# A change to a kernel

A Trainium2 kernel in raw Bass. Each change is traced through the code before it is run; then its result is given, and at the end why.

## The inputs

From the reference program:

~~~python
D_MODEL = 1024
BATCH = 1
SEQ = 256
DEPTH = 2
GRID_W = 64
NA_HEADS = 8
NA_HEAD_DIM = 64
NA_WIDTH = NA_HEADS * NA_HEAD_DIM
NA_WIN_R = 8
NA_WIN_C = 16
DA_HEADS = 4
DA_HEAD_DIM = 64
DA_V_DIM = 2 * DA_HEAD_DIM
DA_WIDTH = DA_HEADS * DA_V_DIM
MIX_WIDTH = NA_WIDTH + DA_WIDTH
IN_COLS = 4 * NA_WIDTH + 4 * DA_WIDTH
Q_BLOCK = 128
T5_BUCKETS = 32
T5_MAX_EXACT = 8
T5_MAX_DIST = 128
NORM_EPS = 1e-6
SUBLN_EPS = 1e-5
N_A_LAYERS = DEPTH // 2
N_B_LAYERS = DEPTH - N_A_LAYERS
POOL_WINDOWS = (2, 4, 8, 16)
N_POOL_GROUPS = len(POOL_WINDOWS)
POOL_GROUP = D_MODEL // N_POOL_GROUPS
HEAD_DIM = 128
N_HEADS = D_MODEL // HEAD_DIM
MOBA_BLOCK = 256
MOBA_TOPK = 3
Q_CHUNK = 64
D_FF = ((8 * D_MODEL // 3 + 255) // 256) * 256
ROPE_THETA = 10000.0
EPS = 1e-6
N_SUBLAYERS = 3
N_MOD = 3 * N_SUBLAYERS
MACARON_WEIGHT = 0.5
_drawn_inputs = setup_inputs
def setup_inputs(seed=0):
    out = dict(first_inputs(seed))
    for name, value in second_inputs(seed + 1).items():
        if name != "x":
            out[name + "_2"] = value
    return out
def setup_inputs(seed=0):
    import zlib
    import numpy as np
    out = dict(_drawn_inputs(seed))
    spreads = {}
    factors = {'norm_g': 5.13,
     'na_rpb': 4.675,
     'subln_g': 8.0,
     'final_g': 4.998,
     'kv_norm_2': 5.571,
     'k_norm_2': 8.0,
     'q_norm_2': 8.0}
    for name, (base, spread) in spreads.items():
        noise = np.random.default_rng([zlib.crc32(name.encode()), seed]).standard_normal(out[name].shape)
        drawn = base * np.exp(spread * noise) if base else spread * noise
        out[name] = __import__('jax').numpy.asarray(drawn.astype(out[name].dtype))
    for name, factor in factors.items():
        out[name] = (out[name] * factor).astype(out[name].dtype)
    return out
~~~

## The kernel

This version passes the check below. Parts that the changes do not touch are left out, as marked.

~~~python
import math
from contextlib import ExitStack
import numpy as np
import concourse.bass as bass
from concourse import mybir
ALU = mybir.AluOpType
ACT = mybir.ActivationFunctionType
AX = mybir.AxisListType
F32 = mybir.dt.float32
F32R = mybir.dt.float32r
P = 128
D = 1024
T = 256
NT = T // P
KC = D // P
DEPTH = 2
# ... lines 17 to 28 stand in the diff
NEG = -1e30
N_VEC = 20
FOLDS = ((0, 1), (2, 3, 4, 5), (6, 7), (8, 9, 10), (11, 12, 13), (14, 15, 16), (17, 18), (19,))
QUAD = 32
QUIET = (("pool", ("up", 0, 1)), ("kv", ("up", 1, 0)))
ADA_RING = 4
# ... lines 35 to 52 left out
IN_GROUPS = (("q", "b"), ("k", "b"), ("v", "b"), ("q", "a"), ("k", "a"), ("v", "a"), ("g", "b"), ("g", "a"))
class Signals:
    def __init__(self, ctx, nc, known):
        self.ctx, self.nc, self.known = ctx, nc, known
        self.sems, self.count, self.seen = {}, {}, {}
    def sem(self, kind):
        if kind not in self.sems:
            self.sems[kind] = self.ctx.enter_context(self.nc.semaphore(kind))
        return self.sems[kind]
    def inc(self, kind, *key):
        self.count[kind] = self.count.get(kind, 0) + 1
        assert (kind, key) not in self.seen, (kind, key)
        self.seen[kind, key] = self.count[kind]
        return self.sem(kind), 1
    def same(self, kind, key, other, other_key):
        self.seen[kind, key] = (other, self.seen[other, other_key])
    def at(self, kind, *key):
        assert not self.known or (kind, key) in self.known, (kind, key)
        value = self.known.get((kind, key), 1)
        if isinstance(value, tuple):
            kind, value = value
        return self.sem(kind), value
# ... lines 75 to 95 left out
        column_groups(("up", layer, i), ffn_in[layer, i],
                      [((g * GC, (g + 1) * GC), (DFF + g * GC, DFF + (g + 1) * GC)) for g in range(NG)])
        row_pairs(("down", layer, i), ffn_out[layer, i])
    for layer in range(DEPTH):
# ... lines 100 to 127 left out
def program(nc, known, x_in, w_in, w_out, ffn_in, ffn_out, pool_w, w_kv, w_q, w_o, ada_w, kv_ada_w,
# ... lines 129 to 134 left out
    HALF_SLOTS = KC // 2
# ... lines 136 to 138 left out
    for layer in range(DEPTH):
# ... lines 140 to 167 left out
        for layer in range(DEPTH):
# ... lines 169 to 174 left out
    with ExitStack() as ctx:
        S = Signals(ctx, nc, known.get("signals", {}))
        job_bank, acc_bank = Banks(known.get("jobs", {})), Banks(known.get("accs", {}))
        def sb(name, shape, dt=F32, where=None):
# ... lines 179 to 192 left out
        ident = sb("ident", [P, P])
# ... lines 194 to 200 left out
        stat = sb("stat", [P, 64])
# ... lines 202 to 209 left out
        ffn_act = hn[:, 1, :].rearrange("p (r t c) -> p r t c", r=2, t=NT)
        with ExitStack() as one:
            qT = {b: sb(f"q{b}T", [P, 4, T], where=one) for b in "ab"}
            kT = {b: sb(f"k{b}T", [P, 4, T], where=one) for b in "ab"}
            vv = {b: sb(f"v{b}", [P, NT, 512], where=one) for b in "ab"}
            gg = {b: sb(f"g{b}", [P, NT, 512], where=one) for b in "ab"}
            lg1 = sb("lg1", [P, 2, NT, T], where=one)
            pr1 = sb("pr1", [P, 4, NT, T], where=one)
            pT1 = sb("pT1", [P, 2, NT, T], where=one)
            bias1 = sb("bias1", [P, BIASES, NT, T], where=one)
# ... lines 220 to 243 left out
        raw_in = [ctx.enter_context(nc.semaphore(f"raw_in{i}")) for i in range(RAW)]
        ada_in = [ctx.enter_context(nc.semaphore(f"ada_in{i}")) for i in range(ADA_RING)]
        bias_in = [ctx.enter_context(nc.semaphore(f"bias_in{i}")) for i in range(BIASES)]
        x_in_sem = [ctx.enter_context(nc.semaphore(f"x_loaded{t}")) for t in range(NT)]
# ... lines 248 to 251 left out
        row_out = {name: ctx.enter_context(nc.semaphore(f"row_out{i}")) for i, name in enumerate(ROWS)}
        row_in = {name: ctx.enter_context(nc.semaphore(f"row_in{i}")) for i, name in enumerate((*ROWS, "final"))}
        stores = [name for steps in ROW_STORES.values() for name in steps.values()]
        half_in = ctx.enter_context(nc.semaphore("first_half_loaded"))
        first_in = ctx.enter_context(nc.semaphore("first_constants_loaded"))
        const_in = ctx.enter_context(nc.semaphore("constants_loaded"))
        late_in = ctx.enter_context(nc.semaphore("late_constants_loaded"))
        mask_in = ctx.enter_context(nc.semaphore("mask_loaded"))
        out_sem = ctx.enter_context(nc.semaphore("out_stored"))
        first_consts = [(ident[:], identity), (gcols[:], norm_cols)]
        consts = [(bcols[:], ada_b_cols),
# ... lines 263 to 268 stand in the diff
            return stat[:, i:i + n]
        NORMS = {"a0": (0, None), "a1": (1, None), "f00": (3, (0, 1)), "pool": (4, (3, 4)),
                 "f01": (5, (6, 7)), "kv": (9, (9, 10)), "f10": (6, (11, 12)), "moba": (7, (14, 15)),
                 "f11": (8, (17, 18))}
        pool_units = set()
        for layer in range(DEPTH):
# ... lines 275 to 306 left out
        def na_stat(h):
            return 4 + 4 * (h % 4)
# ... lines 309 to 315 left out
        def da_stat(h, m):
            return 20 + 4 * (2 * (h % 2) + m)
# ... lines 318 to 329 left out
        def _(sp):
            sp.dma_start(x[:, 0, :], x_in[0:P, :]).then_inc(x_in_sem[0], 16)
            for u in range(NU):
# ... lines 333 to 335 left out
                into = raw[:, u % RAW, :].rearrange("p (k n) -> p k n", k=parts[0].shape[1])
# ... lines 337 to 350 left out
                for j in ada_at(u - 1):
                    if j >= ADA_RING:
                        sp.wait_ge(*S.at("ada_used", j - ADA_RING))
                    part, pair = divmod(j, HALF_SLOTS)
                    w, col = vec_src[part // 2]
                    col += 512 * (part % 2)
                    rows = w[2 * pair * P:(2 * pair + 2) * P, col:col + 512].rearrange("(k p) n -> p k n", p=P)
# ... lines 358 to 371 left out
        def _(pool):
# ... lines 373 to 400 left out
            def rope_keys(g):
                pool.wait_ge(*S.at("kv_copied", g))
                pool.wait_ge(*S.at("trig_ready"))
                for t in range(NT):
                    src = qk[:, t, g * 512:(g + 1) * 512].rearrange("p (h d) -> p h d", d=DH)
# ... lines 406 to 492 left out
        def _(act):
# ... lines 494 to 518 left out
            def stage_second(name, t, scale, shift, part, kind="xT_done"):
# ... lines 520 to 522 left out
                for k in (2 * part, 2 * part + 1):
                    kk = 4 + k
                    block_ = bank(b)[:, k * P:(k + 1) * P]
                    ins = act.activation(block_, block_, ACT.Identity, scale=scale[:, kk:kk + 1],
                                         bias=shift[:, kk:kk + 1] if shift is not None else 0.0)
# ... lines 528 to 539 left out
            def norm(name, last, front=norm_front):
# ... lines 541 to 552 left out
                stat, scaled = front(name, 1)
# ... lines 554 to 557 left out
            def copy_pT(into, b, width, *key):
                act.wait_ge(*S.at("pT_done", *key))
                act.activation(into, bank(b)[:, 0:width], ACT.Copy).then_inc(*S.inc("pT_ready", *key))
            def row_store(name):
# ... lines 562 to 565 left out
                act.activation(mod_lines[:, i % 2, :], bank(job_bank["row", name])[0:KC, 0:P], ACT.Copy).then_inc(
                    *S.inc("row_copied", name))
                act.wait_ge(*S.at("row_copied", name))
                act.dma_start(row_of[name].rearrange("o (k p) -> (o k) p", p=P), mod_lines[:, i % 2, :]).then_inc(
                    row_out[name], 16)
# ... lines 571 to 587 stand in the diff
            act.activation(ccol[:, 1, 0:1], minus_half[:, 0:1], ACT.Exp).then_inc(*S.inc("tables_loaded"))
            def encoder_work(layer, s):
                for what, i in short_work(layer, s):
                    if what == "da_pT":
# ... lines 592 to 600 stand in the diff
                        if i:
                            act.wait_ge(*S.at("sub_squares", layer, i - 1))
                        act.activation(hn[:, :, 512 + i * P:512 + (i + 1) * P],
                                       bank(b)[:, 0:NT * P].rearrange("p (t c) -> p t c", t=NT), ACT.Copy)
# ... lines 605 to 608 left out
                    elif what == "yT":
                        for part in range(2):
                            stage_second(("y", layer), i, subc[:, layer, :], None, part, "yT_done")
                        high_part(("y", layer), i, 1, "yT_done")
                    elif what == "na_scores":
# ... lines 614 to 626 stand in the diff
                act.activation(w_hi[:, 0, 0:UNIT // 2], raw[:, 0, 0:UNIT // 2], ACT.Copy).then_inc(
                    *S.inc("first_hi_ready"))
                act.wait_ge(raw_in[0], 16)
                act.activation(w_hi[:, 0, UNIT // 2:UNIT], raw[:, 0, UNIT // 2:UNIT], ACT.Copy).then_inc(
# ... lines 631 to 642 left out
                for t in range(NT):
                    act.wait_ge(x_in_sem[t], 16)
                    act.activation(hn[:, t, :], x[:, t, :], ACT.Square, accum_out=st(t)).then_inc(
# ... lines 646 to 648 left out
            for layer in range(DEPTH):
# ... lines 650 to 654 left out
                if layer == 0:
# ... lines 656 to 658 left out
                    act.activation(lamt[:, :, 2:4], lamt[:, :, 0:2], ACT.Exp).then_inc(*S.inc("lambda_exp"))
                    load_bias(0)
                    load_bias(1)
                for s in range(32):
                    for g in range(8):
                        if s == group_end(g):
                            what, kind = IN_GROUPS[g]
# ... lines 666 to 669 left out
                            def evacuate(into, fn=ACT.Copy, at=0, scale=1.0):
                                if layer:
                                    return act.activation(into, ps[:, b:b + 2, :], fn, scale=scale)
                                for t in range(NT):
                                    ins = act.activation(into[:, t, :], bank(b + t), fn, scale=st(at + t))
                                return ins
                            if what in "qk":
                                if g:
# ... lines 678 to 684 stand in the diff
                    if column_fill(s):
                        fill(u0 + column_fill(s))
                if layer == DEPTH - 1:
                    act.dma_start(row[:], final_row.broadcast_to([P, D])).then_inc(row_in["final"], 16)
# ... lines 689 to 695 left out
            def final_front(name, t):
                def stat():
                    final_stat(name, t)
                def scaled():
                    act.wait_ge(*S.at("x_ready", "f00", t))
                    act.wait_ge(*S.at("rsqrt_ready", "f00", t))
                    act.activation(hn[:, t, :], hn[:, t, :], ACT.Copy, scale=st(2 + t)).then_inc(
# ... lines 703 to 706 left out
            def final_stat(name, t):
                act.wait_ge(*S.at("x_ready", "fin", t))
                if t:
                    act.wait_ge(*S.at("squares_ready", "f00", 0))
                act.activation(squares_of_x, x[:, t, :], ACT.Square, accum_out=st(t)).then_inc(
# ... lines 712 to 715 left out
            def copy_kT(s):
                if s in K_T:
                    g = K_T[s]
                    for pair in range(2):
                        act.wait_ge(*S.at("kT_done", g, pair))
                        b = job_bank["kT", g, pair]
                        h0 = 4 * g + 2 * pair
                        act.activation(kvT[:, h0:h0 + 2, :].rearrange("p h c -> p (h c)"), bank(b), ACT.Copy).then_inc(
                            *S.inc("kT_ready", g, pair))
            def ffn(layer, i):
                name = ("up", layer, i)
                u0 = first[name]
                def high_act(g):
                    act.wait_ge(*S.at("actT_done", name, g))
                    b = job_bank["actT", name, g]
                    act.activation(a_hi[:, 2 * g:2 * g + 2, :].rearrange("p k c -> p (k c)"), bank(b),
                                   ACT.Copy).then_inc(*S.inc("a_hi_ready", name, g))
                for s in range(4 * NG):
                    for g in range(NG):
                        if s == group_end(g):
                            act.wait_ge(*S.at("acc_done", name, g, 1))
                            if g:
                                act.wait_ge(*S.at("act_ready", name, g - 1))
                            b = acc_bank[(*name, g)]
                            act.activation(ffn_tanh, ps[:, b:b + 2, 0:GC], ACT.Tanh, scale=0.5).then_inc(
# ... lines 741 to 746 stand in the diff
                        row_store(ROW_STORES[name][s])
                    if name == ("up", 0, 0) and s in (38, 42):
                        row_load(ROW_STORES[name][s - 6], pool_rows[:, (s - 38) // 4, :])
# ... lines 750 to 763 left out
            def pooled_high_half(t, half):
                b = job_bank["mix", t, half]
                act.wait_ge(*S.at("mix_done", t, half))
                act.activation(h_hi[:, 4 * half:4 * half + 4, t * P:(t + 1) * P],
                               bank(b).rearrange("p (k c) -> p k c", k=4), ACT.Copy).then_inc(
# ... lines 769 to 791 left out
            for s in range(16):
# ... lines 793 to 798 left out
                for g in [g for g in range(4) if group_end(g) == s]:
                    act.wait_ge(*S.at("acc_done", "kv", g, 1))
                    b = acc_bank["kv", g]
                    into = (qk if g < 2 else kvv)[:, :, (g % 2) * 512:(g % 2) * 512 + 512]
# ... lines 803 to 829 left out
            def mb_exps(t, c, heads=range(4)):
                rs = mb_stat(t, c)
# ... lines 832 to 885 left out
        def _(dve):
# ... lines 887 to 935 left out
            def ada(j):
                part, pair = divmod(j, HALF_SLOTS)
                dve.wait_ge(ada_in[j % ADA_RING], 16 * (j // ADA_RING + 1))
                acc = bank(ADA_BANK)
                for i in range(2):
                    k = 2 * pair + i
                    src, c = ada_raw[:, j % ADA_RING, i, :], ccol[:, 2, k:k + 1]
# ... lines 943 to 945 left out
                    into = ada_acc[:] if k == KC - 1 else acc
# ... lines 947 to 991 left out
            def stage_first(name, t, scale, shift, kind="xT_done"):
                b = job_bank[kind, name, t, 0]
                dve.wait_ge(*S.at(kind, name, t, 0))
                both = bank(b).rearrange("p (k c) -> p k c", k=4)
# ... lines 996 to 1045 left out
            def first_norm():
# ... lines 1047 to 1070 left out
                dve.tensor_scalar(st(0, NT), st(0, NT), 1.0 / D, EPS, ALU.mult, ALU.add).then_inc(
                    *S.inc("mean_ready", "a0"))
                lows(4)
                dve.wait_ge(*S.at("rsqrt_ready", "a0"))
                dve.tensor_scalar(st(2, NT), st(0, NT), 0.5, None, ALU.mult).then_inc(*S.inc("half_root_ready"))
# ... lines 1076 to 1088 stand in the diff
                for layer in range(DEPTH):
                    link(dve.tensor_tensor(lamr[:, layer, 0:4:2, :], lamr[:, layer, 0:4:2, :],
                                           lamr[:, layer, 1:4:2, :], ALU.mult))
                for layer in range(DEPTH):
                    ins = dve.tensor_reduce(lamt[:, layer, 0:2], lamr[:, layer, 0:4:2, :], AX.X, ALU.add)
# ... lines 1094 to 1109 left out
            def rotary_factors():
                for t in range(NT):
                    dve.wait_ge(*S.at("x_ready", "f01", t))
# ... lines 1113 to 1144 left out
            def encoder_work(layer, s):
                for what, h in short_work(layer, s):
                    if what == "ada_reduce":
                        reduce_vectors(h)
                    elif what == "qkT":
                        q_or_k, kind = IN_GROUPS[h]
                        into = (qT if q_or_k == "q" else kT)[kind]
# ... lines 1152 to 1160 stand in the diff
                            bias_wait(n)
                            if h:
# ... lines 1163 to 1169 stand in the diff
                        for m in range(2):
                            if h:
# ... lines 1172 to 1178 stand in the diff
                        dve.wait_ge(*S.at("exp_ready", "da", layer, h, 0))
                        dve.wait_ge(*S.at("exp_ready", "da", layer, h, 1))
                        link(dve.reciprocal(st(r1, 2), st(r1, 2)))
                        link(dve.scalar_tensor_tensor(out=st(r1, 2), in0=st(r1, 2), scalar=lamt[:, layer, 4:5],
                                                      in1=st(r0, 2), op0=ALU.mult, op1=ALU.mult))
# ... lines 1184 to 1187 left out
                        dve.reciprocal(st(52 + NT * h, NT), st(r0, NT)).then_inc(*S.inc("diff_ready", layer, h))
                    elif what == "na_out":
                        r = stat[:, na_stat(2 * h):na_stat(2 * h) + 8].rearrange("p (j c) -> p c j", c=4)[:, 0:NT, :]
                        dve.wait_ge(*S.at("exp_ready", "na", layer, 2 * h + 1))
                        link(dve.reciprocal(r, r))
                        dve.wait_ge(*S.at("out_done", "na", layer, h))
                        b = job_bank["out", "na", layer, h]
                        pair = hn[:, :, h * 2 * DH_NA:(h + 1) * 2 * DH_NA].rearrange("p t (j d) -> p t j d", j=2)
                        dve.tensor_tensor(pair, bank(b)[:, 0:NT * P].rearrange("p (t j d) -> p t j d", t=NT, j=2),
                                          r.unsqueeze(3).broadcast_to([P, NT, 2, DH_NA]), ALU.mult).then_inc(
                            *S.inc("y_ready", "na", layer, h))
                    elif what == "sub_mean":
                        dve.wait_ge(*S.at("sub_squares", layer, HEADS_DA - 1))
                        dve.tensor_scalar(st(44, NT * HEADS_DA), st(44, NT * HEADS_DA), 1.0 / DV_DA, SUB_EPS,
                                          ALU.mult, ALU.add).then_inc(*S.inc("mean_ready", "sub", layer))
# ... lines 1203 to 1257 left out
                dve.tensor_scalar(x[:, t, :], hn[:, t, :], st(t), None, ALU.mult).then_inc(*S.inc("x_ready", "f00", t))
            def ffn(layer, i):
# ... lines 1260 to 1268 left out
                def gate(g):
# ... lines 1270 to 1275 left out
                    dve.tensor_tensor(ffn_act[:, g % 2], ps[:, b:b + 2, GC:2 * GC], ffn_gate, ALU.mult).then_inc(
# ... lines 1277 to 1296 left out
                d = first["down", layer, i]
                fill(d + 2)
                low_act(NG - 1)
# ... lines 1300 to 1305 stand in the diff
            def gate01(t):
                dve.wait_ge(*S.at("acc_done", ("pool",), t))
                both = bank(acc_bank[("pool",), t], 2)
                dve.wait_ge(row_in["pool"], 16)
                dve.tensor_tensor(both, both, pool_gate, ALU.mult).then_inc(*S.inc("gated01", t))
            def add01(t):
                dve.wait_ge(*S.at("gated01", t))
                dve.tensor_tensor(x[:, t, :], bank(acc_bank[("pool",), t], 2), x[:, t, :], ALU.add).then_inc(
                    *S.inc("x_ready", "f01", t))
            def modulate_half(t, half):
# ... lines 1316 to 1322 left out
                dve.tensor_tensor(hn[:, t, c], hn[:, t, c], pool_rows[:, 1, c], ALU.add).then_inc(
# ... lines 1324 to 1361 left out
            def rope_views(t, c):
                src = bank(acc_bank["q", c] + t).rearrange("p (h d) -> p h d", d=DH)
# ... lines 1364 to 1422 left out
            def mb_logits(t, c, heads=range(4)):
                rs = mb_stat(t, c)
# ... lines 1425 to 1440 left out
            def mb_out(t, c):
                rs = mb_stat(t, c)
# ... lines 1443 to 1503 left out
        def _(pe):
            uses, last_job = [], {b: None for b in JOB_BANKS}
            def job(kind, key, freed):
                b = next(iter(last_job))
                before = last_job.pop(b)
                if before:
                    pe.wait_ge(*S.at(*before))
                last_job[b] = freed
                job_bank[(kind, *key)] = b
                return b
# ... lines 1514 to 1619 left out
            def transpose_half(name, t, half, event, waits=()):
                lhs_wait(waits)
                b = job(event, (name, t, half), ("h_lo_ready", name, t, half))
                src = {"f01": x_hat01, "a0": x}.get(name, hn)
# ... lines 1624 to 1632 left out
            def mix_part(half, to, of):
# ... lines 1634 to 1640 left out
                if of == to:
                    ins.then_inc(*S.inc("mix_done", to, half))
# ... lines 1643 to 1653 left out
            def encoder_work(layer, s):
                for what, h in short_work(layer, s):
                    if what == "ada":
                        fold_sums(h)
                    elif what == "qkT":
                        pe.wait_ge(*S.at("qk_staged", layer, h))
                        for pair in range(2):
                            b = job("qkT", (layer, h, pair), ("qkT_half" if pair == 0 else "qkT_ready", layer, h))
                            for c in range(2):
                                for t in range(NT):
                                    col = (2 * pair + c) * P
# ... lines 1665 to 1710 stand in the diff
                        pe.wait_ge(*S.at("v_ready", layer, "b"))
                        pe.wait_ge(*S.at("pT_ready", *key))
                        b = job("out", key, ("sub_squares", layer, h))
                        for t in range(NT):
                            for c in range(NT):
                                ins = pe.matmul(bank(b)[:, t * P:(t + 1) * P], pT1[:, h % 2, c, t * P:(t + 1) * P],
# ... lines 1717 to 1727 left out
            for layer in range(DEPTH):
# ... lines 1729 to 1739 left out
                def freed(g):
                    what, kind = IN_GROUPS[g]
# ... lines 1742 to 1759 left out
            def keys_T(s):
                if s in K_T:
# ... lines 1762 to 1764 left out
                    for pair in range(2):
                        b = job("kT", (g, pair), ("kT_ready", g, pair))
                        for c in range(2):
                            for t in range(NT):
                                col = g * 512 + (2 * pair + c) * P
                                ins = pe.transpose(bank(b)[:, c * T + t * P:c * T + (t + 1) * P],
                                                   rot[:, t, col:col + P], ident[:])
                        ins.then_inc(*S.inc("kT_done", g, pair))
            def ffn(layer, i, norm_name, gate_vec, after_name):
                name, down = ("up", layer, i), ("down", layer, i)
                def actT(g):
                    pe.wait_ge(*S.at("act_ready", name, g))
# ... lines 1777 to 1784 stand in the diff
                    b = job("row", (row_name,), ("row_copied", row_name))
                    pe.transpose(bank(b)[0:KC, 0:P], mods[:, ROWS[row_name], :], ident[:]).then_inc(
                        *S.inc("row_turned", row_name))
# ... lines 1788 to 1914 left out
            o_half(2, 1)
            del last_job[ADA_BANK]
            norm_T("f11", 0)
# ... lines 1918 to 1923 stand in the diff
    start = np.clip(c - WIN_C // 2, 0, GRID_W - WIN_C)
    dr = r[None, :] - r[:, None] + WIN_R - 1
    dc = c[None, :] - c[:, None] + WIN_C - 1
    inside = (c[None, :] >= start[:, None]) & (c[None, :] < start[:, None] + WIN_C)
    assert rows <= WIN_R
    return dr, np.clip(dc, 0, 2 * WIN_C - 2), inside
def t5_index():
    rel = np.arange(T)[None, :] - np.arange(T)[:, None]
    a = np.abs(rel)
    af = np.maximum(a, 1).astype(np.float32)
    large = 8 + (np.log(af / np.float32(8)) / np.float32(math.log(128 / 8)) * np.float32(8)).astype(np.int32)
    return np.where(rel > 0, 16, 0) + np.where(a < 8, a, np.minimum(large, 15))
# ... lines 1936 to 1944 left out
def kernel(**inputs):
    import concourse.bacc as bacc
    from concourse.bass_utils import run_bass_kernel_spmd
    def get(name):
        return np.ascontiguousarray(np.asarray(inputs[name]))
    def cols(a):
        return np.moveaxis(a.reshape(*a.shape[:-1], KC, P), -1, 0)
    def tiles(a):
# ... lines 1953 to 1964 stand in the diff
        "norm_cols": cols(np.concatenate([get("norm_g"), get("final_g")[None], get("norm_g_2").reshape(6, D),
# ... lines 1966 to 1973 stand in the diff
        "qk_rows": np.broadcast_to(np.stack([get("q_norm_2")[0], get("k_norm_2")]), (P, 2, DH)),
        "pool_cols": cols(get("pool_scale_2")[0]),
        "rope": tiles(np.stack([np.cos(angle), np.sin(angle)]).astype(f32).transpose(1, 0, 2).reshape(T, DH))
        .reshape(P, NT, 2, DH // 2),
        "causal": np.concatenate([np.where(np.arange(n)[None, :] <= np.arange(P)[:, None] + n - P, f32(0), f32(NEG))
                                  for n in (P, T)], axis=1).astype(f32),
# ... lines 1980 to 1993 left out
~~~

## The check

Each version is built for the chip and then run in the instruction-level simulator with its race detector on. The run must end, and the outputs must be finite and agree with the reference within bounds. A version can fail by a data race, a semaphore race, a deadlock, NaN or inf, wrong values, a read of memory that it has not written, or a refusal by the build. The simulator fills memory that was never written with NaN and refuses most reads of bytes that still belong to an earlier tile.

## Change 1, to the kernel above

~~~diff
--- before.py
+++ after.py
@@ -17,12 +17,15 @@
 HEADS_NA, DH_NA = 8, 64
 HEADS_DA, DV_DA = 4, 128
 GRID_W, WIN_R, WIN_C = 64, 8, 16
+GRID_R = T // GRID_W
+QB = 64
 DFF = 2816
 GC = 256
 NG = DFF // GC
 NH, DH = 8, 128
 UNIT = 2048
 LOW_PIECE = 512
+X_AWAY, X_BACK = 13, 25
 RAW, RING = 6, 4
 BIASES = 2
 EPS, SUB_EPS = 1e-6, 1e-5
@@ -263,6 +266,17 @@
                   (ccol[:, 0, :], c_cols), (subc[:], sub_cols), (poolc[:], pool_cols),
                   (lamr[:], lam_rows), (qk_norm[:], qk_rows), (trig[:], rope)]
         N_FIRST, N_CONST = 16 * len(first_consts), 16 * len(consts)
+        x_rows = nc.dram_tensor("x_rows", (T, D), F32, kind="Internal").ap()
+        x_away = ctx.enter_context(nc.semaphore("x_away"))
+        x_back = ctx.enter_context(nc.semaphore("x_back"))
+        def grid_row(r):
+            return x[r % 2 * GRID_W:(r % 2 + 1) * GRID_W, r // 2, :]
+        k_mix = kT["b"]
+        v_mix = qT["b"].rearrange("p k c -> p (k c)").rearrange("p (m c) -> p m c", m=2)
+        K_NEAR = [(kT["a"], 0), (k_mix, 0), (k_mix, P), (kT["a"], P)]
+        V_NEAR = [vv["a"][:, 0, :], v_mix[:, 0, :], v_mix[:, 1, :], vv["a"][:, 1, :]]
+        def near_bias(i):
+            return bias1[:, i % BIASES].rearrange("p t k -> p (t k)")[:, 0:NT * P].rearrange("p (t k) -> p t k", t=NT)
         def bank(b, n=1):
             return ps[:, b:b + n, :].rearrange("p b c -> p (b c)")
         def st(i, n=1):
@@ -571,17 +585,17 @@
             def row_load(name, into=row):
                 act.wait_ge(row_out[name], 16)
                 act.dma_start(into[:], row_of[name].broadcast_to([P, D])).then_inc(row_in[name], 16)
-            def exps(s, w, rs, *key):
+            def exps(s, w, rs, n, *key):
                 for t in range(NT):
-                    ins = act.activation(pr1[:, w, t, :], lg1[:, s, t, :], ACT.Exp, bias=st(rs + 2 + t), scale=-1.0,
+                    ins = act.activation(pr1[:, w, t, 0:n], lg1[:, s, t, 0:n], ACT.Exp, bias=st(rs + 2 + t), scale=-1.0,
                                          accum_out=st(rs + t))
                 ins.then_inc(*S.inc("exp_ready", *key))
             def load_bias(i):
                 if i >= len(heads_one):
                     return
                 layer, kind, h = heads_one[i]
-                act.dma_start(bias1[:, i % BIASES], na_bias[layer, h] if kind == "na" else t5_bias[h]).then_inc(
-                    bias_in[i % BIASES], 16)
+                into, src = (near_bias(i), na_bias[layer, h]) if kind == "na" else (bias1[:, i % BIASES], t5_bias[h])
+                act.dma_start(into, src).then_inc(bias_in[i % BIASES], 16)
             for into, src in first_consts:
                 act.dma_start(into, src).then_inc(first_in, 16)
             act.wait_ge(*S.at("minus_half_ready"))
@@ -592,9 +606,8 @@
                         key = ("da", layer, i)
                         copy_pT(pT1[:, i % 2].rearrange("p k q -> p (k q)"), job_bank[("pT", *key)], 512, *key)
                     elif what == "na_pT":
-                        for h in (2 * i, 2 * i + 1):
-                            key = ("na", layer, h)
-                            copy_pT(pT1[:, h % 2].rearrange("p k q -> p (k q)"), job_bank[("pT", *key)], 512, *key)
+                        key = ("na", layer, i)
+                        copy_pT(pT1[:, i % 2].rearrange("p k q -> p (k q)"), job_bank[("pT", *key)], 512, *key)
                     elif what == "da_out":
                         act.wait_ge(*S.at("out_done", "da", layer, i))
                         b = job_bank["out", "da", layer, i]
@@ -614,13 +627,13 @@
                         for h in (2 * i, 2 * i + 1):
                             act.wait_ge(*S.at("row_max_ready", "na", layer, h))
                             load_bias(heads_one.index((layer, "na", h)) + BIASES)
-                            exps(h % 2, h % 4, na_stat(h), "na", layer, h)
+                            exps(h % 2, h % 4, na_stat(h), P, "na", layer, h)
                     elif what == "da_scores":
                         for m in range(2):
                             act.wait_ge(*S.at("row_max_ready", "da", layer, i, m))
                             if m:
                                 load_bias(heads_one.index((layer, "da", i)) + BIASES)
-                            exps(m, 2 * (i % 2) + m, da_stat(i, m), "da", layer, i, m)
+                            exps(m, 2 * (i % 2) + m, da_stat(i, m), T, "da", layer, i, m)
             def first_norm():
                 scale, _ = norm_cols_of("a0")
                 act.wait_ge(half_in, 16)
@@ -678,7 +691,13 @@
                                     act.wait_ge(*S.at("qkT_done", layer, {1: 0, 3: 1, 4: 3}[g], 1))
                                 evacuate(qk_stage).then_inc(*S.inc("qk_staged", layer, g))
                             elif what == "v":
-                                evacuate(vv[kind][:]).then_inc(*S.inc("v_ready", layer, kind))
+                                ins = evacuate(vv[kind][:])
+                                if kind == "a":
+                                    for m, t, rows in ((0, 0, slice(0, P)), (1, 1, slice(0, P)), (0, 1, slice(0, 32)),
+                                                       (1, 0, slice(96, P))):
+                                        ins = act.activation(v_mix[rows, m, :], bank(b + t)[rows], ACT.Copy,
+                                                             scale=1.0 if layer else stat[rows, t:t + 1])
+                                ins.then_inc(*S.inc("v_ready", layer, kind))
                             else:
                                 evacuate(gg[kind][:], ACT.Tanh, 2, 0.5).then_inc(*S.inc("gate_tanh", layer, kind))
                     encoder_work(layer, s)
@@ -741,6 +760,15 @@
                                 *S.inc("tanh_ready", name, g))
                     if s in ACT_T:
                         high_act(ACT_T[s])
+                    if name == ("up", 0, 0) and s == X_AWAY:
+                        for t in range(NT):
+                            act.wait_ge(*S.at("x_ready", "f00", t))
+                            act.dma_start(x_rows[t * P:(t + 1) * P, :], x[:, t, :]).then_inc(x_away, 16)
+                    if name == ("up", 0, 0) and s == X_BACK:
+                        act.wait_ge(x_away, 16 * NT)
+                        for r in range(GRID_R):
+                            act.dma_start(grid_row(r), x_rows.rearrange("(c r) d -> r c d", r=GRID_R)[r]).then_inc(
+                                x_back, 16)
                     if name == ("up", 1, 0):
                         copy_kT(s + 16)
                     if s in ROW_STORES[name]:
@@ -1076,13 +1104,12 @@
                 fill(3)
             def bias_wait(i):
                 dve.wait_ge(bias_in[i % BIASES], 16 * (i // BIASES + 1))
-            def logits(s, rs, i, *key):
-                b = job_bank[("scores", *key)]
+            def logits(s, rs, bias, *key):
+                b, n = job_bank[("scores", *key)], bias.shape[-1]
                 dve.wait_ge(*S.at("scores_done", *key))
                 for t in range(NT):
-                    ins = dve.tensor_tensor_reduce(lg1[:, s, t, :], bank(b)[:, t * T:(t + 1) * T],
-                                                   bias1[:, i % BIASES, t, :], -1.0, 3.0e38, ALU.add, ALU.min,
-                                                   st(rs + 2 + t))
+                    ins = dve.tensor_tensor_reduce(lg1[:, s, t, 0:n], bank(b)[:, t * n:(t + 1) * n], bias[:, t, :], -1.0,
+                                                   3.0e38, ALU.add, ALU.min, st(rs + 2 + t))
                 ins.then_inc(*S.inc("row_max_ready", *key))
             def constants():
                 dve.wait_ge(const_in, N_CONST)
@@ -1152,9 +1179,14 @@
                         for pair in range(2):
                             dve.wait_ge(*S.at("qkT_done", layer, h, pair))
                             b = job_bank["qkT", layer, h, pair]
-                            dve.tensor_scalar(into[:, 2 * pair:2 * pair + 2, :].rearrange("p k c -> p (k c)"), bank(b),
-                                              DH_NA ** -0.5 if q_or_k == "q" else 1.0, None, ALU.mult).then_inc(
-                                *S.inc("qkT_half" if pair == 0 else "qkT_ready", layer, h))
+                            ins = dve.tensor_scalar(into[:, 2 * pair:2 * pair + 2, :].rearrange("p k c -> p (k c)"),
+                                                    bank(b), DH_NA ** -0.5 if q_or_k == "q" else 1.0, None, ALU.mult)
+                            if (q_or_k, kind) == ("k", "a"):
+                                mixed, both = k_mix[:, 2 * pair:2 * pair + 2, :], bank(b).rearrange("p (k c) -> p k c", k=2)
+                                for to, n, at in ((32, 192, 32), (0, 32, P), (P + 96, 32, 96)):
+                                    ins = dve.tensor_scalar(mixed[:, :, to:to + n], both[:, :, at:at + n], 1.0, None,
+                                                            ALU.mult)
+                            ins.then_inc(*S.inc("qkT_half" if pair == 0 else "qkT_ready", layer, h))
                     elif what == "na_scores":
                         for head in (2 * h, 2 * h + 1):
                             n = heads_one.index((layer, "na", head))
@@ -1163,7 +1195,7 @@
                                 dve.wait_ge(*S.at("exp_ready", "na", layer, head - 2))
                             else:
                                 dve.wait_ge(*S.at("exp_ready", "da", layer, HEADS_DA - 1, head))
-                            logits(head % 2, na_stat(head), n, "na", layer, head)
+                            logits(head % 2, na_stat(head), near_bias(n), "na", layer, head)
                     elif what == "da_scores":
                         n = heads_one.index((layer, "da", h))
                         bias_wait(n)
@@ -1172,7 +1204,7 @@
                                 dve.wait_ge(*S.at("exp_ready", "da", layer, h - 1, m))
                             elif layer:
                                 dve.wait_ge(*S.at("exp_ready", "na", layer - 1, HEADS_NA - 2 + m))
-                            logits(m, da_stat(h, m), n, "da", layer, h, m)
+                            logits(m, da_stat(h, m), bias1[:, n % BIASES], "da", layer, h, m)
                     elif what == "diff":
                         w = 2 * (h % 2)
                         r0, r1 = da_stat(h, 0), da_stat(h, 1)
@@ -1300,6 +1332,7 @@
                 fill(d + NG - 1)
             norm("f00", first["up", 0, 0] - 1, final_update)
             ffn(0, 0)
+            dve.wait_ge(x_back, 16 * GRID_R)
             update = add_update(("down", 0, 0), "pool", ("down", 0, 0))
             assert vec_end[4] <= first["down", 0, 0] + 6 and vec_end[7] <= first["pool"] - 1
             u = first["pool"]
@@ -1665,46 +1698,65 @@
                                     ins = pe.transpose(bank(b)[:, c * T + t * P:c * T + (t + 1) * P],
                                                        qk_stage[:, t, col:col + P], ident[:])
                             ins.then_inc(*S.inc("qkT_done", layer, h, pair))
-                    elif what in ("na_scores", "da_scores"):
-                        kind = "a" if what == "na_scores" else "b"
+                    elif what == "da_scores":
                         if h == 0:
-                            pe.wait_ge(*S.at("qkT_ready", layer, 4 if kind == "a" else 1))
-                        keys = [("na", layer, 2 * h + j) if kind == "a" else ("da", layer, h, j) for j in range(2)]
+                            pe.wait_ge(*S.at("qkT_ready", layer, 1))
+                        keys = [("da", layer, h, j) for j in range(2)]
                         b = [job("scores", key, ("row_max_ready", *key)) for key in keys]
                         for t in range(NT):
                             for j in range(2):
                                 rows = slice(j * DH_NA, (j + 1) * DH_NA)
                                 ins = pe.matmul(bank(b[j])[:, t * T:(t + 1) * T],
-                                                qT[kind][rows, h, t * P:(t + 1) * P], kT[kind][rows, h, :],
+                                                qT["b"][rows, h, t * P:(t + 1) * P], kT["b"][rows, h, :],
                                                 start=True, stop=True)
                                 if t == NT - 1:
                                     ins.then_inc(*S.inc("scores_done", *keys[j]))
-                    elif what in ("na_pT", "da_pT"):
-                        for i in range(2 if what == "na_pT" else 1):
-                            if what == "na_pT":
-                                key, w = ("na", layer, 2 * h + i), (2 * h + i) % 4
-                                pe.wait_ge(*S.at("exp_ready", *key))
-                            else:
-                                key, w = ("da", layer, h), 2 * (h % 2)
-                                pe.wait_ge(*S.at("diff_ready", layer, h))
-                            b = job("pT", key, ("pT_ready", *key))
+                    elif what == "na_scores":
+                        if h % 2 == 0:
+                            pe.wait_ge(*S.at("qkT_ready" if h else "qkT_half", layer, 4))
+                        keys = [("na", layer, 2 * h + j) for j in range(2)]
+                        b = [job("scores", key, ("row_max_ready", *key)) for key in keys]
+                        for t in range(NT):
+                            for e in range(2):
+                                keys_of, at = K_NEAR[2 * t + e]
+                                for j in range(2):
+                                    rows = slice(j * DH_NA, (j + 1) * DH_NA)
+                                    ins = pe.matmul(bank(b[j])[e * QB:(e + 1) * QB, t * P:(t + 1) * P],
+                                                    qT["a"][rows, h, t * P + e * QB:t * P + (e + 1) * QB],
+                                                    keys_of[rows, h, at:at + P], start=True, stop=True)
+                                    if t == NT - 1 and e:
+                                        ins.then_inc(*S.inc("scores_done", *keys[j]))
+                    elif what == "da_pT":
+                        key, w = ("da", layer, h), 2 * (h % 2)
+                        pe.wait_ge(*S.at("diff_ready", layer, h))
+                        b = job("pT", key, ("pT_ready", *key))
+                        for t in range(NT):
+                            for c in range(NT):
+                                ins = pe.transpose(bank(b)[:, c * T + t * P:c * T + (t + 1) * P],
+                                                   pr1[:, w, t, c * P:(c + 1) * P], ident[:])
+                        ins.then_inc(*S.inc("pT_done", *key))
+                    elif what == "na_pT":
+                        key = ("na", layer, h)
+                        b = job("pT", key, ("pT_ready", *key))
+                        for j in range(2):
+                            pe.wait_ge(*S.at("exp_ready", "na", layer, 2 * h + j))
                             for t in range(NT):
-                                for c in range(NT):
-                                    ins = pe.transpose(bank(b)[:, c * T + t * P:c * T + (t + 1) * P],
-                                                       pr1[:, w, t, c * P:(c + 1) * P], ident[:])
-                            ins.then_inc(*S.inc("pT_done", *key))
+                                ins = pe.transpose(bank(b)[:, j * T + t * P:j * T + (t + 1) * P],
+                                                   pr1[:, (2 * h + j) % 4, t, 0:P], ident[:])
+                        ins.then_inc(*S.inc("pT_done", *key))
                     elif what == "na_out":
                         pe.wait_ge(*S.at("v_ready", layer, "a"))
                         b = job("out", ("na", layer, h), ("y_ready", "na", layer, h))
+                        pe.wait_ge(*S.at("pT_ready", "na", layer, h))
                         for j in range(2):
                             head = 2 * h + j
-                            pe.wait_ge(*S.at("pT_ready", "na", layer, head))
                             for t in range(NT):
                                 at = t * P + j * DH_NA
-                                for c in range(NT):
-                                    ins = pe.matmul(bank(b)[:, at:at + DH_NA], pT1[:, j, c, t * P:(t + 1) * P],
-                                                    vv["a"][:, c, head * DH_NA:(head + 1) * DH_NA], start=(c == 0),
-                                                    stop=(c == NT - 1))
+                                for e in range(2):
+                                    ins = pe.matmul(bank(b)[e * QB:(e + 1) * QB, at:at + DH_NA],
+                                                    pT1[:, h % 2, j, t * P + e * QB:t * P + (e + 1) * QB],
+                                                    V_NEAR[2 * t + e][:, head * DH_NA:(head + 1) * DH_NA], start=True,
+                                                    stop=True)
                         ins.then_inc(*S.inc("out_done", "na", layer, h))
                     elif what == "da_out":
                         key = ("da", layer, h)
@@ -1777,8 +1829,13 @@
                     b = job("actT", (name, g), ("a_lo_ready", name, g))
                     for t in range(NT):
                         for c in range(2):
-                            ins = pe.transpose(bank(b)[:, c * T + t * P:c * T + (t + 1) * P],
-                                               ffn_act[:, g % 2, t, c * P:(c + 1) * P], ident[:])
+                            into, turn = bank(b)[:, c * T + t * P:c * T + (t + 1) * P], ident[:]
+                            if name == ("up", 0, 0):
+                                n = P // GRID_R
+                                by_row = bank(b)[:, c * T:(c + 1) * T].rearrange("p (r q) -> p r q", r=GRID_R)
+                                into = by_row[:, :, t * n:(t + 1) * n]
+                                turn = ident.rearrange("p (c r) -> p r c", r=GRID_R)
+                            ins = pe.transpose(into, ffn_act[:, g % 2, t, c * P:(c + 1) * P], turn)
                     ins.then_inc(*S.inc("actT_done", name, g))
                 def turn_row(row_name):
                     pe.wait_ge(*S.at("mod_ready", ROWS[row_name]))
@@ -1918,6 +1975,12 @@
             o_half(3, 1)
             ffn(1, 1, "f11", 19, "end")
         return {"signals": S.seen, "jobs": job_bank.given, "accs": acc_bank.given}
+def by_columns():
+    c, r = np.divmod(np.arange(T), GRID_R)
+    return r * GRID_W + c
+def slot_keys():
+    s = np.arange(P)
+    return np.stack([s, s + P * (s < 32), s + P * (s < 96), s + P])
 def dense_bias_index():
     rows = T // GRID_W
     r, c = np.divmod(np.arange(T), GRID_W)
@@ -1953,12 +2016,15 @@
         return np.moveaxis(a.reshape(*a.shape[:-2], NT, P, a.shape[-1]), -3, -2)
     dr, dc, inside = dense_bias_index()
     f32 = np.float32
+    order, slots = by_columns(), slot_keys()
+    near = (order[:, None], order[slots[np.arange(T) // QB]])
+    assert inside[near].sum() == inside.sum()
     ada_b = get("ada_b_2").reshape(DEPTH, 9, D)
     inv = (10000.0 ** (-np.arange(0, DH, 2, dtype=np.float64) / DH)).astype(f32)
     angle = (np.arange(T, dtype=f32)[:, None] * inv[None, :]).astype(np.float64)
     lam = np.stack([get(f"lambda_{n}") for n in ("q1", "k1", "q2", "k2")], axis=1)
     arrays = {
-        "x_in": get("x").reshape(T, D),
+        "x_in": get("x").reshape(T, D)[order],
         "w_in": get("w_in"), "w_out": get("w_out"), "ffn_in": get("ffn_w_in_2"), "ffn_out": get("ffn_w_out_2"),
         "pool_w": get("pool_w_2"), "w_kv": get("w_kv_2"), "w_q": get("w_q_2"), "w_o": get("w_o_2"),
         "ada_w": get("ada_w_2"), "kv_ada_w": get("kv_ada_w_2"),
@@ -1966,8 +2032,8 @@
                                           get("kv_norm_2")[None]])),
         "ada_b_cols": cols(np.concatenate([ada_b[0], get("kv_ada_b_2").reshape(2, D), ada_b[1]])),
         "c_cols": cols(get("c_2")[0]),
-        "na_bias": tiles(np.where(inside, get("na_rpb")[:, :, dr, dc], f32(NEG)).astype(f32)),
-        "t5_bias": tiles(np.moveaxis(get("t5_table")[t5_index()], -1, 0)),
+        "na_bias": tiles(np.where(inside[near], get("na_rpb")[:, :, dr[near], dc[near]], f32(NEG)).astype(f32)),
+        "t5_bias": tiles(np.moveaxis(get("t5_table")[t5_index()[order[:, None], order[None, :]]], -1, 0)),
         "lam_rows": np.broadcast_to(lam, (P, *lam.shape)),
         "sub_cols": np.concatenate([np.ones((P, DEPTH, 4), f32),
                                     np.broadcast_to(get("subln_g").T[:, :, None], (P, DEPTH, 4))], axis=2),
~~~

### Trace

1. Hunks in order.
- Constants: `GRID_R` = 4, `QB` = 64, `X_AWAY` = 13, `X_BACK` = 25.
- Setup: DRAM `x_rows`, two semaphores, and views. `k_mix` is `kT["b"]`; `v_mix` is `qT["b"]` as [128, 2, 512]; `near_bias` is the first 256 floats of a bias slot.
- ACT: `exps` takes a width, `load_bias` a smaller target, and `na_pT` makes one 512-wide copy per head pair. The `v` `"a"` evacuation gains four copies. `x` goes to DRAM and back.
- DVE: `logits` takes a bias view, the `k` `"a"` evacuation gains three pieces, and a wait on `x_back` is added.
- PE: NA scores, pT and out are rewritten, scores and out in 64-query blocks. `actT` for `("up", 0, 0)` permutes tokens.
- Host: `x_in`, `na_bias` and `t5_bias` are reordered.

2. Do the 128 slots cover each query block? Token i is column i//4, row i%4, so a block spans 16 columns, with `start` = clip(c-8, 0, 48).
- Block 0 needs columns 0..22, tokens 0..91; slots are 0..127.
- Block 1 needs columns 8..38, tokens 32..155; `s + P*(s<32)` gives 128..159 and 32..127.
- Block 2 needs columns 24..54, tokens 96..219; the slots give 128..223 and 96..127.
- Block 3 needs columns 40..63, tokens 160..255; the slots give 128..255.
All are covered with no duplicate, and `assert inside[near].sum() == inside.sum()` holds.

3. Does `k_mix` hold those keys? Piece (32, 192, 32) writes 32..223 with the same keys. Piece (0, 32, 128) puts keys 128..159 at 0. Piece (224, 32, 96) puts keys 96..127 at 224. `K_NEAR[1]` reads 0..127 and `K_NEAR[2]` reads 128..255, matching step 2. The pieces are disjoint, read one PSUM bank, and are SBUF writes legal for DVE. The increment is on the last one.

4. Does `v_mix` hold the values? m=0 takes tokens 0..127, then rows 0..31 from tile 1 (128..159). m=1 takes tokens 128..255, then rows 96..127 from tile 0 (96..127). Both match. Layer 0 scales by `stat[rows, t:t+1]`, the same column as `st(0+t)`. Start partitions 0 and 96 are quadrant starts.

5. Those copies overlap on one engine: copy 1 and copy 3 both write `v_mix[0:32, 0]`, and copies 2 and 4 both write `v_mix[96:128, 1]`. No wait separates them. Is this a race? The Trainium skill calls the ScalarE queue strict FIFO, and reports stale same-engine reads after writes, removed by one intervening operation for DVE. Here nothing reads in between; it is write after write with one other ACTIVATE between. Against this, `final_stat` waits on `("squares_ready", "f00", 0)` before rewriting `squares_of_x`, which may be exactly such a wait. The key of that increment is left out. The suspicion stays open as a possible report by the race detector; values come out right if writes land in queue order.

6. Are `qT["b"]` and `kT["b"]` free when overwritten? DVE writes `k_mix` after `qkT_done(layer, 4, pair)`, and ACT writes `v_mix` after the group-5 accumulation. Both are safe if PE issued the last `da_scores` earlier. The order comes from `short_work`, which is left out. The NA work also follows the last DA exp through `S.at("exp_ready", "da", layer, HEADS_DA - 1, head)`. In layer 1, DVE rewrites `qT["b"]` after it waited on each `out_done` of layer 0's NA, whose matmuls read `v_mix`.

7. NA scores. Pair h=0 waits for `qkT_half` of group 4 (chunks 0, 1); h=2 waits for `qkT_ready`; h=1 and h=3 are covered by those. For t=0, e=0, j=0 the output is partitions 0..63, columns 0..127 of `b[0]`, from row tile 0. j=1 goes to `b[1]` from row tile 64. Each row tile keeps its own bank, so the different-row-tiles collision in the Trainium skill's PSUM page does not arise. Every group is one matmul with `start=True`, so clearing bits harms no partial sum. The last one (t=1, e=1) increments, and the skill says MATMULs complete in program order.

8. Softmax and bias. `near_bias` is [128, 2, 128]; the DMA source from `tiles` is [128, 2, 128]. `logits` uses n=128 and reads bank columns `t*128`, which the score matmuls wrote in both halves. `exps` reads `lg1[..., 0:128]` and writes `pr1[..., 0:128]`. Each bias slot still gets one 16-increment per head, so the `bias_wait` counts hold.

9. pT and out. PE takes one bank per pair: j=0, t=0 goes to columns 0..127; j=1, t=1 to 384..511. All 512 columns are written before the copy. ACT writes `pT1[:, i % 2]`, and `na_out` reads `pT1[:, h % 2, j, t*128 + e*64 ...]`, the same place. Reusing a slot after two pairs is looser than writing both slots per pair. PE waits for both `exp_ready` values and then for `pT_ready("na", layer, h)`, which ACT now increments under that key. Output [64, 64] at partitions 0 or 64 is what DVE's `pair` expects.

10. Moving `x`. ACT waits for `x_ready` of f00 for each t, and two DMAs raise `x_away` to 32. It waits for 32 before reading DRAM. Four returns raise `x_back` to 64, and DVE waits for 16*4 = 64 before its update. Only full totals are awaited, so the shared-semaphore hazard does not bite. Row r=3 goes to partitions 64..127 of tile 1 from DRAM rows 3, 7, ..., 255: token 192+c, correct. f00's transposes use `hn`, not `x`. Up (0, 0) has 4*11 = 44 steps, so both 13 and 25 occur.

11. Does the down product come out in row order? `turn` column (r, c) selects token 4c+r of tile t, written at r*64 + t*32 + c. Token 4(32t+c)+r is column 32t+c, row r, so the position is right. Operand and output are both [128, 4, 32], fp32, with 128 moving columns, inside one bank. The skill gives the transpose as `in.T @ identity`, so a permuted identity permutes the output. High and low parts both come from this bank. Later sublayers see row order, as do the row-ordered `causal` and `rope`.

12. T5 bias uses `order` on both axes, matching the reordered DA queries and keys. With `x_in` and `na_bias` also reordered, the first encoder has no other printed position-dependent input.

13. Deadlock: in `na_pT` the bank is taken before the exp waits, but `job` waits only on consumers of earlier banks, which do not depend on this pT. No cycle is seen.

14. Weighing. Indices, counts and shapes close. The riskiest access is the overlapping pair of ACT writes into `v_mix`; strict queue order and the interleaved copy order support it, and step 5 leaves only the detector's view open. Second is reuse of DA's buffers, resting on an unprinted schedule. The forecast is a pass, with a data race as the main alternative.

Verdict before the run: it passes the check (chance of passing: 66 in 100).

### Result

The version failed with a data race.

~~~text
RaceCondition: Single-core race (core 0)
WRITE(qbT) without proper synchronization with prior op WRITE(qbT) which is Activation instruction #83, but this WRITE is only synchronized with Activation instructions through #69.
Prior Instruction I-1548 : ACT Activation out=[dt.float32@qbT_set:[[1024, 128], [1, 512]]] in=[dt.float32@ps_set+1024:[[4096, 128], [1, 512]], 0, dt.float32@stat_set:[[64, 128], [1, 1]], 0] func=ActivationFunctionType.Copy 
Current Instruction I-1550 : ACT Activation out=[dt.float32@qbT_set:[[1024, 32], [1, 512]]] in=[dt.float32@ps_set+1536:[[4096, 32], [1, 512]], 0, dt.float32@stat_set+1:[[64, 32], [1, 1]], 0] func=ActivationFunctionType.Copy 
~~~

## Trying a fix

Step 5 found it: I-1548 is copy 1, `(0, 0, slice(0, P))`; I-1550 is copy 3, on 32 partitions of `qbT`, with ACT synchronized only through #69, not #83. Copies 2 and 4 overlap likewise. Disjoint row ranges need no wait and mend both halves.

~~~diff
--- before.py
+++ after.py
@@ -694,6 +694,6 @@
                                 ins = evacuate(vv[kind][:])
                                 if kind == "a":
-                                    for m, t, rows in ((0, 0, slice(0, P)), (1, 1, slice(0, P)), (0, 1, slice(0, 32)),
-                                                       (1, 0, slice(96, P))):
+                                    for m, t, rows in ((0, 1, slice(0, 32)), (0, 0, slice(32, 64)), (0, 0, slice(64, P)),
+                                                       (1, 1, slice(0, 96)), (1, 0, slice(96, P))):
                                         ins = act.activation(v_mix[rows, m, :], bank(b + t)[rows], ACT.Copy,
                                                              scale=1.0 if layer else stat[rows, t:t + 1])
~~~

The five copies write every row of both halves once, with the same values as before, and `v_ready` still rises on the last one. Ranges starting at 32 and 64 stay within 32 and 64 partitions, so no start should be refused. No semaphore count changes. The remaining risk is a second race that this one hid, chiefly the DMA return into `x` against an earlier reader in left-out lines; a pass is more likely. Chance of passing: 71 in 100.

The patched version passed the check.

The run confirms that the disjoint row ranges satisfy the race detector and keep the outputs right; the patched version was not run on a chip. The patch cures the fault: no `v_mix` element is written twice in one evacuation, so no order between the copies is needed and no wait is added. It gives up no part of the change, at the price of a fifth copy. The second half, which no message reported, had no run of its own.

## Why change 1 failed

By the message, issue order on ACT does not order two overlapping writes; the later one needs a wait or an explicit drain that covers the earlier one (the message counts ACT instructions: synchronized through #69, while the earlier write is #83), or the two must not overlap. Before the change no wait was needed here: in layer 0 `evacuate` writes a separate `into[:, t, :]` for each tile, in layer 1 it writes both tiles with one instruction, and DVE fills `qT["b"]` in separate chunk pairs.

Chip harm is not settled. The Trainium skill gives ScalarE a strict FIFO queue and reports stale same-engine reads after writes; this case is a write after a write with an ACTIVATE between.

The trace in hindsight. Step 5 found the exact pair and then left it open. Its lean, "values come out right if writes land in queue order", answered whether values differ, while the check also fails on an unordered pair. Step 14 then let "strict queue order and the interleaved copy order support it" outweigh the race, as if FIFO issue and one ACTIVATE between counted as synchronisation.

The printed code pointed the other way. In `add01` DVE waits on `gated01`, which DVE itself raises in `gate01`, although the engine is in order; there the later instruction reads what the earlier one wrote, so it is a related case and not the same one. `final_stat` has ACT wait on `("squares_ready", "f00", 0)` before it rewrites `squares_of_x`; which engine raises that key is on a line left out, so it is likely, not certain, a wait of the same kind. Queue order alone is thus not relied on in `add01`, and the added copies had no wait of any kind between them.

Steps 3 and 4 recount correctly. Step 3 also asked whether the `k_mix` pieces are disjoint; the same question put to the four `v_mix` copies would have shown both overlaps and the way out. The patched version keeps the slots, the `k_mix` pieces and the semaphore counts.

To carry over. When a change adds a write that overlaps what an earlier write on the same engine, other than PE, filled, wholly or in part, look for a wait or an explicit drain that covers the earlier write's completion, or split the ranges so that they do not overlap; queue order or one instruction in between does not satisfy this race detector there.
